# A change to a kernel

A Trainium2 kernel in raw Bass. Each change is traced through the code before it is run; then its result is given, and at the end why.

## The inputs

From the reference program:

~~~python
D_MODEL = 1024
BATCH = 1
SEQ = 512
DEPTH = 1
PLE_DIM = 256
NSA_HEADS = 8
NSA_GROUPS = 2
NSA_HPG = NSA_HEADS // NSA_GROUPS
HEAD_DIM = 64
CMP_LEN = 32
CMP_STRIDE = 16
CMP_HIDDEN = 256
SEL_LEN = 64
SEL_TOP = 16
WINDOW = 512
Q_BLOCK = 128
FORCE_SCORE = 1e4
CONV_CH = 512
CONV_WIDTH = 31
D_FF = 2816
FFN_CONV_WIDTH = 3
EPS = 1e-6
NEG = -1e30
NSA_Q = NSA_HEADS * HEAD_DIM
NSA_KV = 3 * 2 * NSA_GROUPS * HEAD_DIM
NSA_GATE = 3 * NSA_HEADS
CONV_IN = 2 * CONV_CH
MERGE = 2 * D_MODEL
N_IN = NSA_Q + NSA_KV + NSA_GATE + CONV_IN + MERGE
IN_SPLITS = (NSA_Q, NSA_Q + NSA_KV, NSA_Q + NSA_KV + NSA_GATE, NSA_Q + NSA_KV + NSA_GATE + CONV_IN)
DEPTH_2 = 2
N_MIXERS = 2
N_HEADS = 16
HEAD_DIM_2 = D_MODEL // N_HEADS
CONV_WIDTH_2 = 3
D_FF_2 = 4 * D_MODEL
N_ATTN = (DEPTH_2 + 1) // 2
N_CONV = DEPTH_2 // 2
RMS_EPS = 1e-6
NEG_INF = -1e30
_drawn_inputs = setup_inputs
def setup_inputs(seed=0):
    out = dict(first_inputs(seed))
    for name, value in second_inputs(seed + 1).items():
        if name != "x":
            out[name + "_2"] = value
    return out
def setup_inputs(seed=0):
    import zlib
    import numpy as np
    out = dict(_drawn_inputs(seed))
    spreads = {}
    factors = {'cmp_pos_k': 64.0,
     'cmp_pos_v': 8.0,
     'conv_b': 2.876,
     'conv_ln_b': 5.488,
     'b_conv_out': 3.117,
     'ffn_conv_b': 2.696,
     'g_ple': 5.619}
    for name, (base, spread) in spreads.items():
        noise = np.random.default_rng([zlib.crc32(name.encode()), seed]).standard_normal(out[name].shape)
        drawn = base * np.exp(spread * noise) if base else spread * noise
        out[name] = __import__('jax').numpy.asarray(drawn.astype(out[name].dtype))
    for name, factor in factors.items():
        out[name] = (out[name] * factor).astype(out[name].dtype)
    return out
~~~

## The kernel

This version passes the check below. Parts that the changes do not touch are left out, as marked.

~~~python
import math
from contextlib import ExitStack
import numpy as np
import concourse.bass as bass
from concourse import mybir
P = 128
S = 512
D = 1024
DC = D // P
HD = 64
NEG = -1e30
BIG = 3e38
EPS = 1e-6
RAW = 3
RING = 3
ROT = 7
NB = 7
UW = 1024
# ... lines 19 to 25 left out
QB = S // P
X_PARTS = ((0, 1), (1, 2), (2, 4), (4, 6), (6, 8))
P_OFF = (0, 128, 384, 768)
CREDIT = 2
LINE = 64
# ... lines 31 to 37 left out
    u, at = 0, {}
    def stage(name, n):
        nonlocal u
        at[name] = u
# ... lines 42 to 69 left out
    U = layout_units()
# ... lines 71 to 78 left out
    U = layout_units()
# ... lines 80 to 84 left out
    return order + [("down", parts - 1)]
def group_sizes():
# ... lines 87 to 93 stand in the diff
    for i in range(4):
        bank[U["cmp_in"] + i] = i
    for t in range(8):
        bank[glu_unit(t)] = (4, 5, 6, 0, 1, 2, 3, 0)[t]
    for n in range(4):
        bank[kv_unit(n)] = (1, 2, 3, 0)[n]
    bank[U["q0"]], bank[U["gates"]] = 2, 0
    for u in range(U["pairs"], U["mix"]):
        bank[u] = u % 2
# ... lines 103 to 105 left out
    at = 4
    for u in range(U["w_out"], U["forget"]):
        if u not in embeds:
            bank[u] = at % ROT
            at += 1
# ... lines 111 to 117 stand in the diff
            bank[u] = at % ROT
            at += 1
    before, holder = {}, {}
    for u in sorted(bank):
        before[u] = holder.get(bank[u])
# ... lines 123 to 128 left out
EARLY_IDLE = 8
LN_ADD = ((0, 1), (4, 0), (7, 3))
# ... lines 131 to 140 stand in the diff
        done[u] = ("unit_done", u + 1)
    for u0 in sorted(groups):
# ... lines 143 to 146 left out
VEC = {}
# ... lines 148 to 154 left out
def build(nc, x_in, p_in, weights, vectors, last_gain, out):
    U = layout_units()
    GROUPS = group_sizes()
    BANK, BANK_BEFORE = bank_table()
    SLOT_DONE = slot_table(GROUPS)
    with ExitStack() as ctx:
        def sb(name, shape, dt=F32, scope=ctx, whole_lines=True):
            tile = scope.enter_context(nc.sbuf_tensor(name, shape, dt))
            rest = -(-(-math.prod(shape[1:]) // 8) * 8) % LINE if whole_lines else 0
            if rest:
                scope.enter_context(nc.sbuf_tensor(name + "_rest", [P, rest], F32))
            return tile
        def sem(name):
            return ctx.enter_context(nc.semaphore(name))
# ... lines 169 to 175 left out
        with ExitStack() as sel:
            prob_s = sb("prob_s", [P, 2, 1280], scope=sel)
        sq = sb("sq", [P, 2, S])
        sq_sum = sb("sq_sum", [P, 1, S])
        T = sb("tile_a", [P, 2, S])
        T2 = sb("tile_b", [P, 2, S])
        vec = sb("vec", [P, NVEC])
        ident = sb("ident", [P, P])
        ident_r = sb("ident_r", [P, P], F32R)
        causal = sb("causal", [P, QB * P])
# ... lines 186 to 192 left out
        token = sb("token", [P, 14], whole_lines=False)
# ... lines 194 to 212 left out
        with ExitStack() as att:
# ... lines 214 to 226 left out
            prob_w = sb("prob_w", [P, 2, 1280], scope=att)
            stat = sb("stat", [P, 3, 2, QB], scope=att)
            with ExitStack() as early:
                blk_lo = sb("blk_lo", [P, 2, 16, 2 * NC1], F32R, early)
            pt_hi = sb("pt_hi", [P, 2, S], F32R, att)
            pt_lo = sb("pt_lo", [P, 2, S], F32R, att)
# ... lines 233 to 244 left out
        with ExitStack() as pl:
            E = sb("ple_e", [P, DC, S], scope=pl)
            G = sb("last_gain", [P, D], scope=pl)
            fin = sb("fin", [P, 20], scope=pl)
        with ExitStack() as fx:
            fq_hi = sb("fq_hi", [P, 2, S], F32R, fx)
# ... lines 251 to 269 stand in the diff
            c3t = sb("c3t", [P, 5, S], scope=c3)
        ps = ctx.enter_context(nc.psum_tensor("ps", [P, 8, S], F32))
        w_loaded = [sem(f"w_loaded{s}") for s in range(RAW)]
        w_hi_ready = sem("w_hi_ready")
        w_ready = sem("w_ready")
        unit_done = sem("unit_done")
        group_used = sem("group_used")
        bank_free = sem("bank_free")
        vec_loaded, p_loaded, out_stored = (sem(n) for n in ("vec_loaded", "p_loaded", "out_stored"))
        x_loaded = [sem(f"x_loaded{c}") for c in range(len(X_PARTS))]
# ... lines 280 to 288 left out
        def stage_sems(stage, *names):
            return {n: sem(f"{stage}_{n}") for n in names}
        s_glu = stage_sems("glu", "t", "sig", "pad")
        s_cmp = stage_sems("cmp", "dup", "blk", "hi", "lo", "gelu", "turned", "ghi", "glo", "out", "khi", "klo")
        s_kv = stage_sems("kv", "hi", "lo", "turned", "zero")
        s_gate = stage_sems("gate", "sig", "turned", "ready")
        s_mrg = stage_sems("merge", "sig", "conv")
        s_ln = stage_sems("ln", "sum", "mean", "cent", "sq", "acc", "var", "sd", "inv", "bc", "n", "act", "hi", "lo")
        s_mix = stage_sems("mix", "a", "b", "hi", "lo")
# ... lines 298 to 304 stand in the diff
        s_ffn = stage_sems("ffn", "tap", "conv", "t2", "gelu", "h", "hhi", "t")
        s_mlp = stage_sems("mlp", "t", "r", "s", "hi")
        s_ple = stage_sems("ple", "phi", "plo", "epe", "e", "t", "sig", "g")
        s_c3 = stage_sems("c3", "t", "zz", "z2", "tap", "y", "hi")
        s_fin = stage_sems("last", "z", "sq", "bias", "root", "inv", "turned", "g", "out")
        last_gain_loaded = sem("last_gain_loaded")
# ... lines 311 to 321 left out
        def _(sp):
# ... lines 323 to 350 left out
        def _(pool):
# ... lines 352 to 365 left out
            for g in range(2):
                cols = own[:, g * HD:(g + 1) * HD]
# ... lines 368 to 370 left out
            def low(u):
                slot = u % RING
                pool.wait_ge(w_hi_ready, u + 1)
                pool.tensor_tensor(w_lo[:, slot, :], w_raw[:, u % RAW, :], w_hi[:, slot, :].bitcast(F32),
                                   ALU.subtract).then_inc(w_ready, 1)
# ... lines 376 to 381 left out
            for half in range(2):
                cols = slice(half * UW // 2, (half + 1) * UW // 2)
# ... lines 384 to 402 stand in the diff
                    low(u)
                    u += 1
                add_squares(n, 3, 4)
                low(u)
# ... lines 407 to 418 left out
        def _(pe):
# ... lines 420 to 443 left out
            def group(u0, k0, k1, xh=xg_hi, xl=xg_lo, ready=None, tiles=None):
                size = GROUPS[u0]
                for k in range(k0, k1):
                    if ready is not None:
                        ready(k)
                    for t in range(*(tiles or (0, size))):
                        u, pos = u0 + (k * size + t) // DC, (k * size + t) % DC
                        if u == 0 and pos == 0:
                            pe.wait_ge(first_ready, 1)
                        elif pos == (DC // 2 if u == 0 else 0):
                            weights_here(u)
                        if k == 0:
                            bank_here(u0 + t)
                        wh, wl = wblock(u, pos)
                        mm = three(ps[:, BANK[u0 + t], :], wh, xh[:, k, :], wl, xl[:, k, :], k == 0, k == DC - 1)
                        if k == DC - 1:
                            mm.then_inc(unit_done, 1)
                        elif pos == DC - 1:
                            mm.then_inc(group_used, 1)
# ... lines 463 to 577 left out
            def head_scores(A, s, qi, terms):
                if s:
                    pe.wait_ge(A["peak"], 2 * s)
                n = (qi + 1) * P
                qs = slice(qi * P, n)
                for t, (a, b) in enumerate(terms):
                    for hd in range(2):
                        rows = slice(hd * HD, (hd + 1) * HD)
                        mm = pe.matmul(ps[:, 2 + hd, 0:n], a[rows, qs], b[rows, 0:n], start=t == 0, stop=t == len(terms) - 1)
                mm.then_inc(A["scores"], 1)
            def head_turn(A, y, kb, probs):
                if y:
                    pe.wait_ge(A["lo"], y)
                for hd in range(2):
                    for qi in range(kb, QB):
                        off = P_OFF[qi] + kb * P
                        mm = pe.transpose(ps[:, 4 + hd, qi * P:(qi + 1) * P], probs[:, hd, off:off + P], ident[:])
                mm.then_inc(A["turned"], 1)
# ... lines 596 to 604 left out
            def fill(n):
                for at in range(made[0], made[0] + n):
                    part(u0 + at // DC, at % DC, at % DC + 1)
                made[0] += n
# ... lines 609 to 633 left out
            def scores(j, qi):
                p, br, par = j // 2, j % 2, j // 2 % 2
                q, k = (q_hi[:, par, :], q_lo[:, par, :]), (kk_hi[:, br, :], kk_lo[:, br, :])
                if qi == 0 and br == 0:
                    pe.wait_ge(s_cs["sub"], p + 1)
                head_scores(A1, QB * j + qi, qi, ((q[0], k[0]), (q[0], k[1]), (q[1], k[0])))
            def event(b):
                return 9 * (b // 2) + 5 * (b % 2)
            def turn(b, kb):
                if kb == 0:
                    pe.wait_ge(A1["probs"], 2 * QB * (b + 1))
                head_turn(A1, event(b) + kb, kb, (prob_s, prob_w)[b % 2])
# ... lines 646 to 743 left out
            def embed_tiles(n, t0, t1):
                for t in range(t0, t1):
# ... lines 746 to 752 left out
                    for k in range(2):
# ... lines 754 to 756 left out
                        else:
                            wh, wl = (w[:, uu % RING, k * S:(k + 1) * S] for w in (w_hi, w_lo))
                            ph, pl_ = (x[:, k, m * P:(m + 1) * P] for x in (p_hi, p_lo))
# ... lines 760 to 789 left out
            ahead = FOX_AHEAD
            made = [3 * DC]
            def fill(n):
                for at in range(made[0], made[0] + n):
# ... lines 794 to 865 stand in the diff
                for kind, p in ffn_order(len(FF2_PARTS)):
                    u0 = U[f"mlp{n}_{kind}{p}"]
# ... lines 868 to 947 left out
        def _(dve):
            def scaled(u, out, done=bank_free):
                dve.wait_ge(unit_done, u + 1)
                dve.tensor_tensor(out, ps[:, BANK[u]:BANK[u] + 1, :], R[:], ALU.mult).then_inc(done, 1)
            def bank(u):
                return ps[:, BANK[u]:BANK[u] + 1, :]
            def low(out, x, hi, done):
                dve.tensor_tensor(out, x, hi.bitcast(F32), ALU.subtract).then_inc(done, 1)
# ... lines 956 to 962 left out
            def norm_inverse(n):
# ... lines 964 to 966 left out
                dve.reciprocal(rms_c[:, 1, :], rms_c[:, 0, :]).then_inc(inv_done, 1)
# ... lines 968 to 970 left out
                                         ALU.mult, ALU.subtract).then_inc(prep_lo, 1)
            dve.memset(ones[:], 1.0).then_inc(c_dve, 1)
# ... lines 973 to 980 stand in the diff
                for hd in range(2):
                    other = t[:, hd, :, :, (1 - hd) * HD:(2 - hd) * HD].rearrange("p a b c -> p (a b) c")
                    dve.tensor_scalar(other, ones[:, 0:HD].unsqueeze(1).to_broadcast([P, 2 * QB, HD]), 0.0, None,
# ... lines 984 to 1015 left out
            def blocks(kv, pos):
                for g in range(2):
                    src = kv_dup[:, 2 * kv + g, :].rearrange("p (c s) -> p s c", s=16)
                    for half in range(2):
                        o = blk[:, kv, 8 * half:8 * half + 8, g * NC1:(g + 1) * NC1]
                        at = VEC[pos] + 8 * half
# ... lines 1022 to 1091 left out
            dve.memset(token[:, 12:13], 0.0).then_inc(bank_free, 1)
            dve.wait_ge(s_cmp["khi"], 2)
            for g in range(2):
                rows = slice(g * HD, (g + 1) * HD)
                low(kc_lo[rows, 0:NC1], ps[rows, 4, g * NC1:(g + 1) * NC1], kc_hi[rows, 0:NC1], s_cmp["klo"])
            dve.wait_ge(s_cmp["khi"], 3)
# ... lines 1098 to 1122 stand in the diff
                dve.wait_ge(A["inv"], s + 1)
                for hd in range(2):
# ... lines 1125 to 1133 stand in the diff
                    query_low(counted[1])
                    counted[1] = None
                while counted[0] < n // DC:
                    at = counted[0]
# ... lines 1138 to 1150 left out
                dve.tensor_reduce(c_stat[:, 0], sc, AX.X, ALU.max).then_inc(s_cs["stat"], 1)
# ... lines 1152 to 1156 left out
                dve.tensor_reduce(c_stat[:, 1], prob_heads[p % 2], AX.X, ALU.add).then_inc(s_cs["stat"], 1)
# ... lines 1158 to 1171 left out
            def event(b):
                return 9 * (b // 2) + 5 * (b % 2)
            def out_low(p):
                dve.wait_ge(A1["ohi"], p + 1)
                low(o_lo[:, p, :], ps[:, 6, :], o_hi[:, p, :], A1["olo"])
# ... lines 1177 to 1181 left out
                dve.tensor_tensor(ln_sum[:], x, conv_acc[:, ct, :], ALU.add).then_inc(s_ln["sum"], 1)
            def ln_squares(ct):
                dve.wait_ge(s_ln["sq"], ct + 1)
                if ct == 0:
                    dve.tensor_copy(T[:, 1, :], sq[:, 0, :]).then_inc(s_ln["acc"], 1)
                else:
                    dve.wait_ge(s_ln["acc"], ct)
                    dve.tensor_tensor(T[:, 1, :], T[:, 1, :], sq[:, ct % 2, :], ALU.add).then_inc(s_ln["acc"], 1)
            acc4 = [conv_acc[:, ct, :] for ct in range(CT)]
            for j in range(9):
                p, br, b = j // 2, j % 2, j - 1
                for i in range(QB):
# ... lines 1194 to 1200 stand in the diff
                            dve.wait_ge(s_gate["ready"], 1)
                    nsa_evict(nsa_made(j, i - 1) if i else nsa_made(j - 1, QB - 1) if j else 0)
# ... lines 1203 to 1206 left out
                    if j < 8:
                        head_normalise(A1, QB * j + i, i, stat, (prob_s, prob_w)[br],
                                       lambda hd: gates[:, i, 8 * (1 + br) + 4 * hd + p:8 * (1 + br) + 4 * hd + p + 1])
                    if b >= 0:
                        if i == 0 and b % 2:
# ... lines 1212 to 1218 stand in the diff
                        cmp_peak(p + 1)
                    if (j, i) in LN_ADD:
# ... lines 1221 to 1307 left out
            def ple_gate(n, norm_n, dst):
# ... lines 1309 to 1311 left out
                def gate(m):
# ... lines 1313 to 1348 left out
            u0 = U["fox"]
            def fox_scaled(n):
# ... lines 1351 to 1357 stand in the diff
                    dve.wait_ge(A2["qkhi"], 2 * p + 1)
                    dve.scalar_tensor_tensor(fq_lo[:, par:par + 1, :], bank(u0 + n), HD ** -0.5, fq_hi[:, par:par + 1, :].bitcast(F32),
                                             ALU.mult, ALU.subtract).then_inc(bank_free, 1)
                elif which == 1:
                    dve.wait_ge(A2["qkhi"], 2 * p + 2)
                    low(fk_lo[:, par:par + 1, :], bank(u0 + n), fk_hi[:, par:par + 1, :], bank_free)
            uu = U["forget"]
            dve.wait_ge(unit_done, uu + 1)
            f0, f1, f2, f3 = (logf[:, n, :] for n in range(4))
# ... lines 1367 to 1369 left out
            dve.memset(f3, 1.0).then_inc(s_fg["dve"], 1)
            dve.wait_ge(bank_free, uu + 1)
            dve.tensor_scalar(f1, f0, vec[:, VEC["b_forget"]:VEC["b_forget"] + 1], 0.0, ALU.add, ALU.min).then_inc(s_fg["dve"], 1)
            fox_low(0)
            fox_low(1)
            fox_scaled(2)
            dve.wait_ge(s_fg["act"], 3)
# ... lines 1377 to 1436 stand in the diff
                    dve.wait_ge(squared, DC * (n - 1) + m + 1)
                    if m:
# ... lines 1439 to 1531 left out
            dve.tensor_scalar(fin[:, 8:12], fin[:, 0:4], 1.0 / D, EPS, ALU.mult, ALU.add).then_inc(s_fin["bias"], 1)
# ... lines 1533 to 1543 left out
        def _(act):
            def copy_hi(out, x, done, scale=1.0):
                act.activation(out, x, ACT.Copy, scale=scale).then_inc(done, 1)
            split = [0]
            def highs(n):
                for u in range(split[0], min(n, U["end"])):
                    if u >= RING:
                        name, count = SLOT_DONE[u - RING]
                        act.wait_ge(group_used if name == "group_used" else unit_done, count)
                    act.wait_ge(w_loaded[u % RAW], 16 * (u // RAW + 1))
                    act.activation(w_hi[:, u % RING, :], w_raw[:, u % RAW, :], ACT.Copy).then_inc(w_hi_ready, 1)
                split[0] = max(split[0], min(n, U["end"]))
# ... lines 1556 to 1620 left out
            def values_high(j):
                act.wait_ge(s_kv["turned"], j + 1)
                for hd in range(2):
                    cols = slice(hd * HD, (hd + 1) * HD)
# ... lines 1625 to 1659 left out
            for g in range(2):
                rows = slice(g * HD, (g + 1) * HD)
                copy_hi(kc_hi[rows, 0:NC1], ps[rows, 4, g * NC1:(g + 1) * NC1], s_cmp["khi"])
            act.wait_ge(s_cmp["out"], 3)
            copy_hi(vc_hi[:], ps[0:2 * NC1, 5, 0:P], s_cmp["khi"])
# ... lines 1665 to 1687 stand in the diff
                    at = counted[0]
                    counted[0] += 1
                    if at < 15 and at % 5 == 0:
# ... lines 1691 to 1693 left out
            def cmp_exps(p):
                act.wait_ge(s_cs["sub"], p + 1)
                act.activation(prob_c[:, p % 2], prob_c[:, p % 2], ACT.Exp).then_inc(s_cs["exp"], 1)
# ... lines 1697 to 1699 left out
            def event(b):
                return 9 * (b // 2) + 5 * (b % 2)
# ... lines 1702 to 1707 left out
            for j in range(9):
                p, br, b = j // 2, j % 2, j - 1
                for i in range(QB):
# ... lines 1711 to 1715 left out
                    if b >= 0:
                        if i == 0 and b % 2:
# ... lines 1718 to 1724 stand in the diff
                        for ct in (2 * i, 2 * i + 1):
                            act.wait_ge(s_ln["cent"], ct + 1)
# ... lines 1727 to 1853 left out
            def fox_high(n):
                p, which, par = n // 3, n % 3, n // 3 % 2
                highs(u0 + n + 1 + RING)
                if which < 2:
                    act.wait_ge(A2["qk"], 2 * p + which + 1)
                    copy_hi((fq_hi, fk_hi)[which][:, par:par + 1, :], bank(u0 + n), A2["qkhi"], (HD ** -0.5, 1.0)[which])
            taken(U["forget"])
            f0, f1, f2, f3 = (logf[:, n, :] for n in range(4))
            act.activation(f2, f0, ACT.Abs, bias=vec[:, VEC["b_forget"]:VEC["b_forget"] + 1]).then_inc(s_fg["act"], 1)
            act.wait_ge(s_fg["act"], 1)
            act.activation(f2, f2, ACT.Exp, scale=-1.0).then_inc(s_fg["act"], 1)
            fox_high(0)
            fox_high(1)
# ... lines 1867 to 1916 stand in the diff
                    if embed is not None and m < 4:
                        embed_tiles(embed, *((3, 5), (5, 7), (7, 8), (8, 8))[m])
# ... lines 1919 to 2001 left out
def _pack(w, rows=None, cols=None):
# ... lines 2003 to 2008 left out
    U = layout_units()
# ... lines 2010 to 2032 left out
    gate = np.zeros((D, P), f)
# ... lines 2034 to 2046 left out
    gate = np.zeros((D, P), f)
# ... lines 2048 to 2067 left out
    for u0, n in group_sizes().items():
# ... lines 2069 to 2076 left out
    for name, key in (("g_mix", "g_mix"), ("g_ffn", "g_ffn"), ("g_ple", "g_ple"), ("g_final", "g_final"), ("norm2", "norm_g_2"),
                      ("conv_b", "conv_b"), ("ln_g", "conv_ln_g"), ("ln_b", "conv_ln_b"), ("b_conv_out", "b_conv_out"),
                      ("ffn_w", "ffn_conv_w"), ("ffn_b", "ffn_conv_b"), ("conv3_w", "conv_w_2")):
# ... lines 2080 to 2107 left out
~~~

## The check

Each version is built for the chip and then run in the instruction-level simulator with its race detector on. The run must end, and the outputs must be finite and agree with the reference within bounds. A version can fail by a data race, a semaphore race, a deadlock, NaN or inf, wrong values, a read of memory that it has not written, or a refusal by the build. The simulator fills memory that was never written with NaN and refuses most reads of bytes that still belong to an earlier tile.

## Change 1, to the kernel above

~~~diff
--- before.py
+++ after.py
@@ -87,7 +87,7 @@
     U = layout_units()
     sizes = {"cmp_in": 5, "w_out": 2, "ffn_up0": 4, "forget": 4, "fox_out": 2, "mlp1_up0": 5, "conv3": 5, "conv3_out": 3,
              "mlp2_up0": 5}
-    return {**{U[stage]: n for stage, n in sizes.items()}, U["ple1"] + 2: 5}
+    return {**{U[stage]: n for stage, n in sizes.items()}, U["ple1"] + 2: 5, U["fox_out"] + 2: 2}
 def bank_table():
     U = layout_units()
     bank = {}
@@ -111,7 +111,6 @@
     bank.update(zip(range(U["forget"], U["fox"] + 3), (2, 4, 5, 6)))
     for u in range(U["fox"] + 3, U["fox_out"]):
         bank[u] = u % 2
-    bank[U["fox"] + 5] = NB
     at = 0
     for u in range(U["fox_out"], U["end"]):
         if u not in embeds:
@@ -131,10 +130,12 @@
 NSA_FILL = [((2, 2),) * 4] + [((2, 2), (2, 2), (2, 2), (2, 2, 1)), ((2, 1, 2), (2, 1), (2, 2), (2, 1))] * 4
 def nsa_made(j, i):
     return sum(sum(map(sum, phase)) for phase in NSA_FILL[:j]) + sum(map(sum, NSA_FILL[j][:i + 1]))
-FOX_AHEAD = 24
-FOX_FILL = [(2, 2, 3, 4, 2, 1, 1, 2, 1, 1, 1, 1)] * 6 + [(2, 2, 2, 3, 2, 1, 1, 1, 1, 1, 1, 1)]
-def fox_made(p, i):
-    return 3 * DC + FOX_AHEAD + sum(map(sum, FOX_FILL[:p])) + sum(FOX_FILL[p][:i + 1])
+FOX_AHEAD = 22
+FOX_FILL = [((3, 2), (2, 2), (2, 2), (2, 2))] + [((3, 3), (3, 3), (3, 2), (3, 2))] * 4 + [
+    ((3, 2), (3, 2), (3, 2), (2, 1)), ((3, 3), (3, 3), (3, 1), (1, 0)), ((3, 3), (0, 0), (0, 0), (0, 0))]
+def fox_made(j, i, first=False):
+    pieces = [n for phase in FOX_FILL[:j] for step in phase for n in step] + [n for step in FOX_FILL[j][:i] for n in step]
+    return 3 * DC + FOX_AHEAD + sum(pieces) + FOX_FILL[j][i][0] + (0 if first else FOX_FILL[j][i][1])
 def slot_table(groups):
     done, passed = {}, 0
     for u in range(layout_units()["end"]):
@@ -251,19 +252,17 @@
             fq_lo = sb("fq_lo", [P, 2, S], F32R, fx)
             fk_hi = sb("fk_hi", [P, 2, S], F32R, fx)
             fk_lo = sb("fk_lo", [P, 2, S], F32R, fx)
-            fv = sb("fv", [P, 1, S], scope=fx)
-            fv_hi = sb("fv_hi", [P, QB, P], F32R, fx)
-            fv_lo = sb("fv_lo", [P, QB, P], F32R, fx)
-            fprob = sb("fprob", [P, 2, 1280], scope=fx)
+            fv_both = sb("fv_both", [P, 2, 2, QB, P], F32R, fx)
+            fprob = sb("fprob", [P, 2, 2, 1280], scope=fx)
             fstat = sb("fstat", [P, 3, 2, QB], scope=fx)
             fpt_hi = sb("fpt_hi", [P, 2, S], F32R, fx)
             fpt_lo = sb("fpt_lo", [P, 2, S], F32R, fx)
+            gate_row = sb("gate_row", [P, 2, 1280], scope=fx)
+            fv, fo_sum, c_rows = T, T2[:, 0, :], T2[:, 1, :]
             with ExitStack() as early:
                 logf = sb("logf", [P, 4, S], scope=early)
             fo_hi = sb("fo_hi", [P, DC, S], F32R, fx)
             fo_lo = sb("fo_lo", [P, DC, S], F32R, fx)
-            c_rows = sb("c_rows", [P, S], scope=fx)
-            gate_row = sb("gate_row", [P, 2, QB, S], scope=fx)
         with ExitStack() as c3:
             cy_hi = sb("cy_hi", [P, DC, S], F32R, c3)
             cy_lo = sb("cy_lo", [P, DC, S], F32R, c3)
@@ -298,7 +297,7 @@
         att_names = ("scores", "peak", "exps", "inv", "probs", "turned", "hi", "lo", "pv", "ohi", "olo")
         A1 = stage_sems("nsa", *att_names, "q", "qhi")
         s_cs = stage_sems("cmp_att", "scores", "sub", "exp", "stat", "probs")
-        A2 = stage_sems("fox", *att_names, "qk", "qkhi", "vturned", "vhi", "vlo", "crow", "clanded")
+        A2 = stage_sems("fox", *att_names, "qk", "qkhi", "vturned", "vhi", "vlo", "crow", "clanded", "orest", "osum")
         c_stored = sem("c_stored")
         c_dram = nc.dram_tensor("c_dram", (16, S), F32, kind="Internal").ap()
         s_fg = stage_sems("forget", "dve", "act")
@@ -384,19 +383,23 @@
                 pool.wait_ge(first_hi if half == 0 else w_hi_ready, 1)
                 pool.tensor_tensor(w_lo[:, 0, cols], w_raw[:, 0, cols], w_hi[:, 0, cols].bitcast(F32),
                                    ALU.subtract).then_inc(first_ready if half == 0 else w_ready, 1)
-            def gate_rows(p):
-                own_block = gate_row[:, :, :, S - P:S].rearrange("p h q s -> p (h q) s")
-                pool.wait_ge(A2["clanded"], 64 * (p + 1))
-                pool.tensor_tensor(own_block, own_block, causal[:, S - P:S].unsqueeze(1).to_broadcast([P, 2 * QB, P]),
+            def gate_rows(p, qi):
+                own_block = gate_row[:, :, P_OFF[qi] + qi * P:P_OFF[qi] + (qi + 1) * P]
+                pool.wait_ge(A2["clanded"], 16 * (QB * p + qi + 1))
+                pool.tensor_tensor(own_block, own_block, causal[:, S - P:S].unsqueeze(1).to_broadcast([P, 2, P]),
                                    ALU.add).then_inc(A2["crow"], 1)
-            gates_after = {U["fox"] + 6: 0, **{U["fox"] + fox_made(p, 3) // DC + RING: p + 1 for p in range(7)}}
+            gates_after = {U["fox"] + 6: [(0, qi) for qi in range(QB)]}
+            for p in range(7):
+                for qi in range(QB):
+                    at = fox_made(p, qi + 1) if qi < QB - 1 else fox_made(p + 1, 0)
+                    gates_after.setdefault(U["fox"] + at // DC + RING - 1, []).append((p + 1, qi))
             u = 1
             for n, u0, embed in ((5, U["forget"], False), (7, U["mlp1_up0"], False), (9, U["ple1"] + 2, True),
                                  (11, U["conv3"], False), (13, U["mlp2_up0"], False), (15, U["ple2"] + 2, True)):
                 while u < u0 + (2 if embed else 3):
                     low(u)
-                    if u in gates_after:
-                        gate_rows(gates_after[u])
+                    for p, qi in gates_after.get(u, ()):
+                        gate_rows(p, qi)
                     u += 1
                 add_squares(n, 1, 3)
                 if embed:
@@ -794,72 +797,68 @@
                     part(u0 + at // DC, at % DC, at % DC + 1)
                 made[0] += n
             def fox_here(k):
-                pe.wait_ge(A2["olo"], CREDIT + 2 * k + 2)
-            def fill_out(k):
-                group(U["fox_out"], k, k + 1, fo_hi, fo_lo, fox_here)
+                pe.wait_ge(A2["olo"], k + 1)
+            def fill_out(which, k):
+                group(U["fox_out"] + 2 * which, k, k + 1, fo_hi, fo_lo, fox_here)
             pe.wait_ge(r_done, copies(5))
             fill(ahead)
-            def fox_pair(p):
+            def fox_scores(p, qi):
                 par = p % 2
                 q, k = (fq_hi[:, par, :], fq_lo[:, par, :]), (fk_hi[:, par, :], fk_lo[:, par, :])
-                def scores(qi):
-                    e, n = 8 * p + 2 * qi, (qi + 1) * P
-                    if e:
-                        pe.wait_ge(A2["peak"], e)
-                    qs = slice(qi * P, n)
-                    for t, (a, b) in enumerate(((q[0][:, qs], k[0]), (q[0][:, qs], k[1]), (q[1][:, qs], k[0]))):
-                        for hd in range(2):
-                            rows = slice(hd * HD, (hd + 1) * HD)
-                            mm = pe.matmul(ps[:, 2 + hd, 0:n], a[rows, :], b[rows, 0:n], start=t == 0, stop=t == 2)
-                            if t == 2:
-                                mm.then_inc(A2["scores"], 1)
-                def v_turn():
-                    pe.wait_ge(bank_free, u0 + 3 * p + 3)
-                    pe.wait_ge(A2["lo"], CREDIT + 8 * p)
-                    for tb in range(QB):
-                        mm = pe.transpose(ps[:, 4, tb * P:(tb + 1) * P], fv[:, 0, tb * P:(tb + 1) * P], ident[:])
-                    mm.then_inc(A2["vturned"], 1)
-                def turn(hd, kb):
-                    e = 8 * p + 4 * hd + kb
-                    pe.wait_ge(A2["lo"], e + 1)
-                    if kb == 0:
-                        pe.wait_ge(A2["probs"], CREDIT + 8 * p + 7 + hd)
-                    for qi in range(kb, QB):
-                        off = P_OFF[qi] + kb * P
-                        mm = pe.transpose(ps[:, 4 + kb % 2, qi * P:(qi + 1) * P], fprob[:, hd, off:off + P], ident[:])
-                    mm.then_inc(A2["turned"], 1)
-                def pv(hd, kb):
-                    pe.wait_ge(A2["lo"], 8 * p + 4 * hd + kb + 1 + CREDIT)
-                    o = ps[:, 6 + hd, kb * P:S]
-                    ph, pl = (t[:, kb % 2, kb * P:S] for t in (fpt_hi, fpt_lo))
-                    pe.matmul(o, fv_hi[:, kb, :], ph, start=kb == 0, stop=False)
-                    pe.matmul(o, fv_hi[:, kb, :], pl, start=False, stop=False)
-                    pe.matmul(o, fv_lo[:, kb, :], ph, start=False, stop=kb == QB - 1).then_inc(A2["pv"], 1)
-                def more(i):
-                    if p < 7:
-                        fill(FOX_FILL[p][i])
-                    elif i < DC - 1:
-                        fill_out(i)
-                pe.wait_ge(bank_free, u0 + 3 * p + 2)
-                scores(0); more(0)
-                scores(1); v_turn(); more(1)
-                scores(2); more(2)
-                scores(3); more(3)
-                pe.wait_ge(A2["vlo"], p + 1)
-                pe.wait_ge(A2["olo"], p * 2 + 1)
-                turn(0, 0); turn(0, 1); more(4); pv(0, 0); turn(0, 2); more(5); pv(0, 1); turn(0, 3); more(6); pv(0, 2)
-                turn(1, 0); pv(0, 3); turn(1, 1); more(7)
-                pe.wait_ge(A2["olo"], p * 2 + 2)
-                if p == 0:
-                    pe.wait_ge(bank_free, u0 + 6)
-                pv(1, 0); turn(1, 2); more(8); pv(1, 1); turn(1, 3); more(9); pv(1, 2); more(10); pv(1, 3); more(11)
-            for p in range(8):
-                fox_pair(p)
-            for _ in range(6):
-                pe.matmul(ps[:, 2, :], ident_r[:], ident_r[:].unsqueeze(1).to_broadcast([P, QB, P]), start=True, stop=True)
+                if qi == 0:
+                    pe.wait_ge(bank_free, u0 + 3 * p + 2)
+                head_scores(A2, QB * p + qi, qi, ((q[0], k[0]), (q[0], k[1]), (q[1], k[0])))
+            def fox_value_turn(p):
+                turned = ps[:, 4:6, :].rearrange("p a (b c) -> p (a b) c", c=2 * P)
+                pe.wait_ge(bank_free, u0 + 3 * p + 3)
+                for tb in range(QB):
+                    mm = pe.transpose(turned[:, tb, 0:P], fv[:, p % 2, tb * P:(tb + 1) * P], ident[:])
+                mm.then_inc(A2["vturned"], 1)
+            def fox_turn(p, kb):
+                if kb == 0:
+                    pe.wait_ge(A2["probs"], 2 * QB * (p + 1))
+                    pe.wait_ge(A2["vlo"], 2 * (p + 1))
+                head_turn(A2, QB * p + kb, kb, fprob[:, p % 2])
+            def fox_values(p, kb):
+                if kb == 0 and p:
+                    pe.wait_ge(A2["osum"], 2 * p)
+                pe.wait_ge(A2["lo"], QB * p + kb + 1)
+                for hd in range(2):
+                    o, v = ps[:, 6 + hd, kb * P:S], fv_both[:, p % 2, hd, kb, :]
+                    pe.matmul(o, v, fpt_hi[:, hd, kb * P:S], start=kb == 0, stop=False)
+                    mm = pe.matmul(o, v, fpt_lo[:, hd, kb * P:S], start=False, stop=kb == QB - 1)
+                mm.then_inc(A2["pv"], 1)
+            out_pieces = {(7, 1, 0): (0, 0), (7, 1, 1): (0, 1), (7, 2, 0): (0, 2), (7, 2, 1): (0, 3), (7, 3, 0): (0, 4), (7, 3, 1): (0, 5),
+                          (8, 0, 0): (1, 0), (8, 0, 1): (1, 1), (8, 1, 0): (1, 2), (8, 1, 1): (1, 3), (8, 2, 1): (0, 6), (8, 3, 1): (1, 4)}
+            def fox_fill(j, i, piece):
+                if j < 8:
+                    fill(FOX_FILL[j][i][piece])
+                if (j, i, piece) in out_pieces:
+                    fill_out(*out_pieces[j, i, piece])
+            for j in range(9):
+                p = j - 1
+                for i in range(QB):
+                    if j < 8:
+                        fox_scores(j, i)
+                    elif i == 0:
+                        pe.wait_ge(A2["peak"], 64)
+                    fox_fill(j, i, 0)
+                    if p >= 0:
+                        if i:
+                            fox_values(p, i - 1)
+                        elif p:
+                            fox_values(p - 1, QB - 1)
+                        fox_turn(p, i)
+                    if j < 8 and i == QB - 1:
+                        fox_value_turn(j)
+                    fox_fill(j, i, 1)
+            fox_values(7, QB - 1)
+            fill_out(1, 5)
+            fill_out(1, 6)
+            fill_out(0, 7)
+            fill_out(1, 7)
             u0 = U["fox_out"]
-            group(u0, DC - 1, DC, fo_hi, fo_lo, fox_here)
-            for u in range(u0 + GROUPS[u0], U["mlp1_up0"]):
+            for u in range(u0 + 4, U["mlp1_up0"]):
                 unit(u, fo_hi, fo_lo)
             between(6, U["mlp1_up0"], (0, 2), 10)
             def mlp(n, norm_n, prep):
@@ -973,8 +972,6 @@
             dve.memset(mean_col[:], 1.0 / D).then_inc(c_dve, 1)
             dve.memset(mean_ch[:], 1.0 / (CT * P)).then_inc(c_dve, 1)
             dve.memset(eps_col[:], EPS).then_inc(c_dve, 1)
-            for n, key in enumerate(("exps", "lo", "olo", "probs")):
-                dve.memset(token[:, n + 1:n + 2], 0.0).then_inc(A2[key], CREDIT)
             dve.memset(token[:, 9:10], 0.0).then_inc(s_mrg["sig"], CREDIT)
             dve.wait_ge(c_dve, 1)
             for t in (vv_hi, vv_lo):
@@ -1098,25 +1095,12 @@
             dve.tensor_tensor(vc_lo[:], ps[0:2 * NC1, 5, 0:P], vc_hi[:].bitcast(F32), ALU.subtract).then_inc(s_cmp["klo"], 2)
             dve.wait_ge(s_kv["lo"], 2)
             scaled(U["gates"], T[:, 0:1, :])
-            def masked_peak(A, st, pr, qi, hd, mask):
+            def head_peaks(A, s, qi, st, probs, masks):
                 n = (qi + 1) * P
-                dve.tensor_tensor_reduce(pr[:, hd, P_OFF[qi]:P_OFF[qi] + n], ps[:, 2 + hd, 0:n], mask[:, QB * P - n:], -1.0, BIG,
-                                         ALU.add, ALU.min, st[:, 0, hd, qi:qi + 1]).then_inc(A["peak"], 1)
-            def normalise(A, e, i, par, st, pr, qi, gate=None):
-                dve.wait_ge(A["exps"], e + 1 + CREDIT)
-                dve.wait_ge(A["probs"], i + CREDIT)
-                dve.reciprocal(st[:, 2, par, qi:qi + 1], st[:, 1, par, qi:qi + 1]).then_inc(A["inv"], 1)
-                dve.wait_ge(A["inv"], i + 1)
-                row = pr[:, P_OFF[qi]:P_OFF[qi] + (qi + 1) * P]
-                dve.tensor_scalar(row, row, st[:, 2, par, qi:qi + 1], gate, ALU.mult,
-                                  ALU.bypass if gate is None else ALU.mult).then_inc(A["probs"], 1)
-            def split_turned(A, e, b, pt, kb):
-                dve.wait_ge(A["hi"], e + 1)
-                low(pt[1][:, b, kb * P:S], ps[:, 4 + b, kb * P:S], pt[0][:, b, kb * P:S], A["lo"])
-            def head_peaks(A, s, qi, st, probs):
                 dve.wait_ge(A["scores"], s + 1)
                 for hd in range(2):
-                    masked_peak(A, st, probs, qi, hd, causal)
+                    dve.tensor_tensor_reduce(probs[:, hd, P_OFF[qi]:P_OFF[qi] + n], ps[:, 2 + hd, 0:n], masks[hd], -1.0, BIG,
+                                             ALU.add, ALU.min, st[:, 0, hd, qi:qi + 1]).then_inc(A["peak"], 1)
             def head_normalise(A, s, qi, st, probs, gate=None):
                 dve.wait_ge(A["exps"], 2 * s + 2)
                 dve.reciprocal(st[:, 2, :, qi:qi + 1], st[:, 1, :, qi:qi + 1]).then_inc(A["inv"], 1)
@@ -1125,9 +1109,9 @@
                     row = probs[:, hd, P_OFF[qi]:P_OFF[qi] + (qi + 1) * P]
                     dve.tensor_scalar(row, row, st[:, 2, hd, qi:qi + 1], None if gate is None else gate(hd), ALU.mult,
                                       ALU.bypass if gate is None else ALU.mult).then_inc(A["probs"], 1)
-            def head_low(A, y, kb):
+            def head_low(A, y, kb, hi, lo):
                 dve.wait_ge(A["hi"], y + 1)
-                low(pt_lo[:, :, kb * P:S], ps[:, 4:6, kb * P:S], pt_hi[:, :, kb * P:S], A["lo"])
+                low(lo[:, :, kb * P:S], ps[:, 4:6, kb * P:S], hi[:, :, kb * P:S], A["lo"])
             counted = [0, None]
             def nsa_evict(n):
                 if counted[1] is not None:
@@ -1194,7 +1178,7 @@
                     if j < 8:
                         if j == 0 and i == 0:
                             cmp_peak(0)
-                        head_peaks(A1, QB * j + i, i, stat, (prob_s, prob_w)[br])
+                        head_peaks(A1, QB * j + i, i, stat, (prob_s, prob_w)[br], 2 * [causal[:, (QB - 1 - i) * P:]])
                         if j == 0 and i == 0:
                             dve.wait_ge(s_gate["turned"], 1)
                             dve.tensor_copy(gates[:], ps[:, 4, 0:QB * 32].rearrange("p (a b) -> p a b", b=32)).then_inc(s_gate["ready"], 1)
@@ -1212,7 +1196,7 @@
                             cmp_low(b // 2)
                         elif i == 0 and b:
                             out_low(b // 2 - 1)
-                        head_low(A1, event(b) + i, i)
+                        head_low(A1, event(b) + i, i, pt_hi, pt_lo)
                     if tapped[0] < CT * CONV_TAPS:
                         taps(1)
                     if br and i == QB - 1 and j < 7:
@@ -1351,7 +1335,7 @@
                 if n % 3 < 2:
                     scaled(u0 + n, bank(u0 + n), A2["qk"])
                 else:
-                    scaled(u0 + n, fv[:])
+                    scaled(u0 + n, fv[:, n // 3 % 2:n // 3 % 2 + 1, :])
             def fox_low(n):
                 p, which, par = n // 3, n % 3, n // 3 % 2
                 if which == 0:
@@ -1377,60 +1361,52 @@
             dve.wait_ge(s_fg["dve"], 2)
             dve.tensor_tensor(f0, f2, f1, ALU.subtract).then_inc(s_fg["dve"], 1)
             dve.wait_ge(s_fg["dve"], 3)
-            dve.tensor_tensor_scan(c_rows[:], f3, f0, 0.0, ALU.mult, ALU.add).then_inc(s_fg["dve"], 1)
+            dve.tensor_tensor_scan(c_rows, f3, f0, 0.0, ALU.mult, ALU.add).then_inc(s_fg["dve"], 1)
             counted = [3, 3]
-            def fox_evict(p, i):
-                if p == 7:
-                    return
+            def fox_evict(made):
                 while counted[1] < counted[0]:
                     fox_low(counted[1])
                     counted[1] += 1
-                ended = 5 if (p, i) == (0, 0) else fox_made(p, i) // DC
-                while counted[0] < ended:
+                while counted[0] < made // DC:
                     fox_scaled(counted[0])
                     counted[0] += 1
-            def fox_pair(p):
-                e0 = 8 * p
-                def mx(qi):
-                    for hd in range(2):
-                        dve.wait_ge(A2["scores"], e0 + 2 * qi + hd + 1)
-                        masked_peak(A2, fstat, fprob, qi, hd, gate_row[:, hd, qi, :])
-                def nrm(qi):
-                    for hd in range(2):
-                        e = e0 + 2 * qi + hd
-                        normalise(A2, e, e, hd, fstat, fprob[:, hd, :], qi)
-                def lo(hd, kb):
-                    split_turned(A2, e0 + 4 * hd + kb, kb % 2, (fpt_hi, fpt_lo), kb)
-                def out_low(p, hd):
+            def fox_value_low(p):
+                turned = ps[:, 4:6, :].rearrange("p a (b c) -> p (a b) c", c=2 * P)
+                dve.wait_ge(A2["vhi"], 2 * (p + 1))
+                for hd in range(2):
+                    cols, rest = (slice(n * HD, (n + 1) * HD) for n in (hd, 1 - hd))
+                    low(fv_both[:, p % 2, hd, :, rest], turned[:, :, cols], fv_both[:, p % 2, hd, :, cols], A2["vlo"])
+            def fox_out_sum(p):
+                for hd in range(2):
                     rows = slice(hd * HD, (hd + 1) * HD)
-                    dve.wait_ge(A2["ohi"], 2 * p + hd + 1)
-                    low(fo_lo[rows, p:p + 1, :], ps[rows, 6 + hd:7 + hd, :], fo_hi[rows, p:p + 1, :], A2["olo"])
-                def evict(i):
-                    fox_evict(p, i)
-                dve.wait_ge(A2["crow"], p + 1)
-                mx(0)
-                if p:
-                    fox_evict(p - 1, 11)
-                    out_low(p - 1, 1)
-                nrm(0)
-                mx(1); evict(0); nrm(1)
-                dve.wait_ge(A2["vhi"], p + 1)
-                low(fv_lo[:], ps[:, 4, :].rearrange("p (a b) -> p a b", b=P), fv_hi[:], A2["vlo"])
-                mx(2); evict(1); nrm(2)
-                mx(3); evict(2); nrm(3)
-                evict(3)
-                lo(0, 0); lo(0, 1); evict(4); lo(0, 2); evict(5); lo(0, 3); evict(6); lo(1, 0); out_low(p, 0); lo(1, 1); evict(7)
-                lo(1, 2); evict(8); lo(1, 3); evict(9); evict(10)
-                if p == 7:
-                    out_low(7, 1)
-            while counted[0] < 5:
-                fox_scaled(counted[0])
-                counted[0] += 1
-            while counted[1] < counted[0]:
-                fox_low(counted[1])
-                counted[1] += 1
-            for p in range(8):
-                fox_pair(p)
+                    dve.wait_ge(A2["orest"], 2 * p + hd + 1)
+                    dve.tensor_tensor(fo_sum[rows, :], ps[rows, 6 + hd, :], fo_sum[rows, :], ALU.add).then_inc(A2["osum"], 1)
+            def fox_out_low(p):
+                dve.wait_ge(A2["ohi"], p + 1)
+                low(fo_lo[:, p, :], fo_sum, fo_hi[:, p, :], A2["olo"])
+            fox_evict(fox_made(0, 0) - sum(FOX_FILL[0][0]))
+            fox_evict(0)
+            for j in range(9):
+                p = j - 1
+                for i in range(QB):
+                    if j < 8:
+                        n = (i + 1) * P
+                        dve.wait_ge(A2["crow"], QB * j + i + 1)
+                        head_peaks(A2, QB * j + i, i, fstat, fprob[:, j % 2], [gate_row[:, hd, P_OFF[i]:P_OFF[i] + n] for hd in range(2)])
+                        fox_evict(fox_made(j, i) - sum(FOX_FILL[j][i]))
+                        head_normalise(A2, QB * j + i, i, fstat, fprob[:, j % 2])
+                    if p >= 0:
+                        if i == 0 and p:
+                            fox_out_sum(p - 1)
+                        head_low(A2, QB * p + i, i, fpt_hi, fpt_lo)
+                        if i == 0 and p:
+                            fox_out_low(p - 1)
+                    if j < 8 and i == QB - 1:
+                        fox_value_low(j)
+                    if j < 8:
+                        fox_evict(fox_made(j, i, True))
+            fox_out_sum(7)
+            fox_out_low(7)
             def branch_out(u0, n):
                 for m in range(DC):
                     dve.wait_ge(unit_done, u0 + m + 1)
@@ -1665,23 +1641,15 @@
             highs(U["gates"] + 1 + RING)
             taken(U["gates"])
             act.activation(ln_sum[:], T[:, 0, :], ACT.Sigmoid).then_inc(s_gate["sig"], 1)
-            def exps(A, e, par, st, pr, qi):
-                act.wait_ge(A["peak"], e + 1)
-                row = pr[:, P_OFF[qi]:P_OFF[qi] + (qi + 1) * P]
-                act.activation(row, row, ACT.Exp, scale=-1.0, bias=st[:, 0, par, qi:qi + 1],
-                               accum_out=st[:, 1, par, qi:qi + 1]).then_inc(A["exps"], 1)
-            def turned_hi(A, e, b, pt, kb):
-                act.wait_ge(A["turned"], e + 1)
-                copy_hi(pt[:, b, kb * P:S], ps[:, 4 + b, kb * P:S], A["hi"])
             def head_exps(A, s, qi, st, probs):
                 for hd in range(2):
                     act.wait_ge(A["peak"], 2 * s + hd + 1)
                     row = probs[:, hd, P_OFF[qi]:P_OFF[qi] + (qi + 1) * P]
                     act.activation(row, row, ACT.Exp, scale=-1.0, bias=st[:, 0, hd, qi:qi + 1],
                                    accum_out=st[:, 1, hd, qi:qi + 1]).then_inc(A["exps"], 1)
-            def head_high(A, y, kb):
+            def head_high(A, y, kb, hi):
                 act.wait_ge(A["turned"], y + 1)
-                copy_hi(pt_hi[:, :, kb * P:S], ps[:, 4:6, kb * P:S], A["hi"])
+                copy_hi(hi[:, :, kb * P:S], ps[:, 4:6, kb * P:S], A["hi"])
             counted = [0]
             def nsa_evict(n):
                 while counted[0] < n // DC:
@@ -1718,7 +1686,7 @@
                             cmp_high(b // 2)
                         elif i == 0 and b:
                             out_high(b // 2 - 1)
-                        head_high(A1, event(b) + i, i)
+                        head_high(A1, event(b) + i, i, pt_hi)
                     if br and i == QB - 1 and j < 7:
                         cmp_exps(p + 1)
                     if j == 8 and i < 2:
@@ -1867,50 +1835,60 @@
             act.wait_ge(s_fg["act"], 2)
             act.activation(f2, f2, ACT.Ln, bias=ones[:, 0:1]).then_inc(s_fg["act"], 1)
             fox_high(2)
-            def gates_to_rows(p):
-                for qi in range(QB):
-                    n = (qi + 1) * P
-                    act.dma_start(gate_row[:, :, qi, S - n:S], c_dram[2 * p:2 * p + 2, 0:n].unsqueeze(0).to_broadcast([P, 2, n])).then_inc(
-                        A2["clanded"], 16)
+            def gates_to_rows(p, qi):
+                n = (qi + 1) * P
+                act.dma_start(gate_row[:, :, P_OFF[qi]:P_OFF[qi] + n], c_dram[2 * p:2 * p + 2, 0:n].unsqueeze(0).to_broadcast([P, 2, n])).then_inc(
+                    A2["clanded"], 16)
             act.wait_ge(s_fg["dve"], 4)
             act.dma_start(c_dram, c_rows[0:16, :]).then_inc(c_stored, 16)
             highs(u0 + 7)
             act.wait_ge(c_stored, 16)
-            gates_to_rows(0)
+            for qi in range(QB):
+                gates_to_rows(0, qi)
             split_up_to = [3]
-            def fox_evict(p, i):
-                if p == 7:
-                    return
-                while split_up_to[0] < fox_made(p, i) // DC:
+            def fox_evict(made):
+                while split_up_to[0] < made // DC:
                     fox_high(split_up_to[0])
                     split_up_to[0] += 1
-            def fox_pair(p):
-                e0 = p * 8
-                def ex(qi):
-                    for hd in range(2):
-                        exps(A2, e0 + 2 * qi + hd, hd, fstat, fprob[:, hd, :], qi)
-                def hi(hd, kb):
-                    turned_hi(A2, e0 + (4 * hd + kb), kb % 2, fpt_hi, kb)
-                def out_hi(hd):
-                    rows = slice(hd * HD, (hd + 1) * HD)
-                    act.wait_ge(A2["pv"], e0 + 4 * (hd + 1))
-                    copy_hi(fo_hi[rows, p:p + 1, :], ps[rows, 6 + hd:7 + hd, :], A2["ohi"])
-                def evict(i):
-                    fox_evict(p, i)
-                ex(0); ex(1); evict(0)
+            def fox_value_high(p):
+                turned = ps[:, 4:6, :].rearrange("p a (b c) -> p (a b) c", c=2 * P)
                 act.wait_ge(A2["vturned"], p + 1)
-                copy_hi(fv_hi[:], ps[:, 4, :].rearrange("p (a b) -> p a b", b=P), A2["vhi"])
-                ex(2); evict(1); ex(3)
-                if p < 7:
-                    gates_to_rows(p + 1)
-                evict(2); evict(3)
-                hi(0, 0); hi(0, 1); evict(4); hi(0, 2); evict(5); hi(0, 3); evict(6); hi(1, 0); out_hi(0); hi(1, 1); evict(7)
-                hi(1, 2); evict(8); hi(1, 3); evict(9); evict(10); out_hi(1); evict(11)
-            while split_up_to[0] < (3 * DC + FOX_AHEAD) // DC:
-                fox_high(split_up_to[0])
-                split_up_to[0] += 1
-            for p in range(8):
-                fox_pair(p)
+                for hd in range(2):
+                    cols = slice(hd * HD, (hd + 1) * HD)
+                    copy_hi(fv_both[:, p % 2, hd, :, cols], turned[:, :, cols], A2["vhi"])
+            def fox_out_rest(p):
+                act.wait_ge(A2["pv"], QB * (p + 1))
+                act.wait_ge(A2["olo"], p)
+                for hd in range(2):
+                    rows, other = (slice(n * HD, (n + 1) * HD) for n in (hd, 1 - hd))
+                    act.activation(fo_sum[rows, :], ps[other, 6 + hd, :], ACT.Copy).then_inc(A2["orest"], 1)
+            def fox_out_high(p):
+                act.wait_ge(A2["osum"], 2 * (p + 1))
+                copy_hi(fo_hi[:, p, :], fo_sum, A2["ohi"])
+            fox_evict(fox_made(0, 0) - sum(FOX_FILL[0][0]))
+            for j in range(9):
+                p = j - 1
+                for i in range(QB):
+                    if j < 8:
+                        head_exps(A2, QB * j + i, i, fstat, fprob[:, j % 2])
+                        if j < 7:
+                            gates_to_rows(j + 1, i)
+                        fox_evict(fox_made(j, i) - sum(FOX_FILL[j][i]))
+                    elif i == 1:
+                        highs(U["fox_out"] + 4)
+                    if p >= 0:
+                        if i == 0 and p:
+                            fox_out_rest(p - 1)
+                    if j < 8 and i == QB - 1:
+                        fox_value_high(j)
+                    if p >= 0:
+                        head_high(A2, QB * p + i, i, fpt_hi)
+                        if i == 0 and p:
+                            fox_out_high(p - 1)
+                    if j < 8:
+                        fox_evict(fox_made(j, i, True))
+            fox_out_rest(7)
+            fox_out_high(7)
             def post(k, n, u0, layer, which, embed=None):
                 def made(m):
                     act.wait_ge(post_x, DC * k + m + 1)
~~~

### Trace

1. Hunks in order.
- `group_sizes`: `fox_out+2` becomes a second group of 2.
- `bank_table`: `fox+5` moves from bank 7 to `u % 2`.
- `FOX_FILL`/`fox_made`: pieces per (phase, step, half); `FOX_AHEAD` is 22.
- Tiles: `fv_both`, two-phase `fprob`, packed `gate_row` [P,2,1280]; `fv`=T, `fo_sum` and `c_rows` in T2.
- Semaphores `orest`, `osum` added; `CREDIT` memsets for A2 removed.
- Pool: `gate_rows(p, qi)`, wait on `clanded` per qi.
- PE: phases j=0..8, banks 2-3 scores, 4-5 turns, 6-7 values, out pieces.
- DVE and ACT: peaks with masks, value split, out sum, evictions, one gate DMA per (p, qi).

2. Piece totals. 24+22=46 before the loop. The rows of `FOX_FILL` sum to 17, 4×22, 18, 17 and 6, so 146. 46+146=192=24·8, hence every fox unit is finished at (7,0). `fox_out` pieces start at (7,1,0), after it.

3. Out groups. Banks are 0,1 for the first pair and 2,3 for the second. Do banks 2,3 collide with the scores? The second group starts at (8,0,0), after `pe.wait_ge(A2["peak"], 64)`, and 32 score events at two peaks each give 64. `fox_here(k)` needs `olo` k+1: at (7,3,1) it is 6, and `fox_out_low(5)` runs at (7,0); at (8,0,0) onwards at most 7, from (8,0). The last pieces need 8, after `fox_out_low(7)`. Unit completions stay in order: (0,7) comes before (1,7).

4. Values. `fv_both[.., hd, :, cols]` holds high parts and `rest` holds low parts of the same head. The product leaves the low sum on the other 64 partitions. `fox_out_rest` copies `ps[other, 6+hd]` to `fo_sum[rows]`, and DVE adds `ps[rows, 6+hd]`: one PSUM input, one SBUF input. Both halves of `fv_both` are written before `fox_turn(p,0)`, which waits `vlo` 2(p+1). The arithmetic is right.

5. Does `fox_value_turn(j)` overwrite banks 4-5 while (p,3) is still being read? It writes columns 0:128 and 256:384 of each bank; turn 3 wrote 384:512. For the bank clash, ACT runs `fox_value_high(j)`, which waits `vturned` j+1, before `head_high(p,3)`, and `head_low` follows `hi`. So the PE write has finished before those reads.

6. Reuse of `fpt_hi`: `head_high(p,0)` follows `fox_out_rest(p-1)`, which waits `pv` 4p, so the preceding `fox_values(p-1,3)` has read it. Reuse of `fo_sum`: `act.wait_ge(A2["olo"], p)`. Reuse of banks 6-7: `pe.wait_ge(A2["osum"], 2 * p)`. These close.

7. Gate rows, reuse side. `gates_to_rows(j+1,i)` follows `head_exps(j,i)`, which waits both peaks, the last readers of those columns. The write is ordered after the reads.

8. Gate rows, landing side. The old code waited `64 * (p + 1)`, the total of all four DMAs, and the next four were issued only after peaks that depend on that wait. Now `for qi in range(QB): gates_to_rows(0, qi)` issues four DMAs in a row, each adding 16 to the one semaphore `clanded`. Pool after `low(fox+6)` waits `16 * (QB * p + qi + 1)`: 16, 32, 48, 64. Is 16 proof that the qi=0 DMA landed? All four are in flight with nothing between them. The Trainium skill's DMA page says a DMA runs on up to 16 engines that finish independently, and that when two in-flight DMAs share a semaphore, increments of the later one can fill the count of the earlier. Thus 16 can be made of parts of DMAs 0 to 3.

9. Does a later line order the DMAs? In a middle trip, ACT issues (j+1,0) after `head_exps(j,0)` and (j+1,1) after `head_exps(j,1)`; the second does not depend on the landing of the first. Pool waits 16·(4(j+1)+1) for the first. Nothing on ACT waits for `clanded`. So the wait is ambiguous in steady state too, and Pool's add on `own_block` and DVE's peak can take bytes before they land. By contrast `w_loaded[u % RAW]` and `x_loaded[c]` are one semaphore per slot or part. This is a semaphore race on every schedule.

10. Q tiles, double-buffered by `par`. Unit 6 is q for p=2, par 0, the same half that `fox_scores(0, 3)` reads. Unit 6 ends at piece 56. Pieces: 46, (0,0) gives 51, (0,1) gives 55, (0,2) first half gives 57. So unit 6 ends on PE before `fox_scores(0,3)` is issued. ACT at the end of (0,2) calls `fox_evict(fox_made(0, 2, True))` = 57, 57//8=7, hence `fox_high(6)`, whose copy waits `qk` 5 from DVE's `scaled(6)`, which also runs at the end of (0,2). It writes `fq_hi[:, 0]`. `fox_scores(0,3)` waits `peak` 6 and signals `scores` 4; ACT awaits neither that nor a later peak first. That is an unordered write against a read.

11. Is the middle safe? Unit 9 ends at 80: 63, 69, 75, then 78 at (1,2,0), 80 at (1,2,1). The eviction with 80 comes at (1,3), after `head_peaks` and `head_exps` for that step, so the scores are complete there. Only phase 0 slips among these two.

12. `fv`=T reuse: unit 3p+2 ends at 24(p+1), for p=2 at 72, and `fox_value_turn(0)` is issued at 46+13+2=61, before it in PE order. Closed.

13. Pool cycle? (7,3) is keyed at 192//8+2=26, whose high part comes from `fox_high(23)` at (7,1), while `crow` 32 is first needed at (7,3). No cycle. Space: removed 34 KiB, added 38 KiB per partition; the total is left out.

14. Ranking. Two faults remain: the shared `clanded` count, met at the first gate rows, before unit 6 is finished; and the `fq_hi` overwrite against scores (0,3), met a little later. The first has different increments able to meet one wait, so the forecast is a semaphore race, with a data race as the alternative should the detector take same-queue DMAs as ordered.

Verdict before the run: it fails with a semaphore race (chance of passing: 7 in 100).

### Result

The version failed with a semaphore race.

~~~text
SemaphoreRace: Pool (I-1120) waits for semaphore $210 fox_clanded >= 16, which can be met by Activation (I-17090) (incremented it to 16) and also by Activation (I-17093) (incremented it to 64): on hardware the wait may pass after either.
~~~

## Trying a fix

Step 8 found it: I-1120 is Pool's wait for 16 in `gate_rows(0, 0)`, and I-17090 and I-17093 (count 64) are the `gates_to_rows` DMAs of phase 0, qi 0 and 3. ACT must await each landing. Step 10's `fq_hi` slip is mended too.

~~~diff
--- before.py
+++ after.py
@@ -1825,4 +1825,6 @@
                 if which < 2:
                     act.wait_ge(A2["qk"], 2 * p + which + 1)
+                    if p > 1:
+                        act.wait_ge(A2["peak"], 2 * QB * (p - 1))
                     copy_hi((fq_hi, fk_hi)[which][:, par:par + 1, :], bank(u0 + n), A2["qkhi"], (HD ** -0.5, 1.0)[which])
             taken(U["forget"])
@@ -1838,4 +1840,6 @@
             def gates_to_rows(p, qi):
                 n = (qi + 1) * P
+                if p or qi:
+                    act.wait_ge(A2["clanded"], 16 * (QB * p + qi))
                 act.dma_start(gate_row[:, :, P_OFF[qi]:P_OFF[qi] + n], c_dram[2 * p:2 * p + 2, 0:n].unsqueeze(0).to_broadcast([P, 2, n])).then_inc(
                     A2["clanded"], 16)
~~~

Only one gate DMA is in flight, so later increments follow those that Pool's wait counts. `fox_high(6)` waits for peak 8, hence for scores (0,3). Neither wait closes a cycle: phase 0's rows are already issued, and `highs` runs before the peak wait. No semaphore or space is added. The left-out lines and a further fault hidden behind the first remain the risk. Chance of passing: 76 in 100.

The patched version passed the check.

The pass confirms both added waits together; no run tested the `peak` wait alone, and the patched version was not run on a chip. The wait in `gates_to_rows` cures the race but adds more order than needed: each gate DMA waits for the one before, so their overlap is given up. "ACT must await each landing" is too strong, since one semaphore per `qi` would also close the race.

## Why change 1 failed

On a DMA semaphore the wait of one count needs every increment that it does not count to be ordered after the wait, or after the increments that it does count. The rule follows from the message and from the Trainium skill's DMA page, by which in-flight DMAs that share a semaphore can fill each other's count. Before the change Pool waited for the whole batch, `64 * (p + 1)`, and the next batch was issued after peaks that depend on that wait. A chip could be harmed too: by that page the add could touch rows that have not landed (not run).

The trace in hindsight. The forecast was right. Steps 8 and 9 decided it, for phase 0 and for the later phases.

Step 10's second fault is supported by recount: 46, 51, 55, 57 puts the end of unit 6 (56) inside (0,2,0), so `fox_high(6)` could write `fq_hi` while `fox_scores(0, 3)` reads it. No run shows this alone. The patched version orders it: for p = 2 `fox_high` waits for `peak` 8, which the scores of (0,3) precede. Step 13 left the space total open because lines are left out; the failing version was built and reached the simulator, and the patch adds no tile.

To carry over. When one batch wait on a DMA semaphore is split into waits per transfer, check that each increment that a wait does not count is ordered after that wait or after the increments that it counts. When an overlap schedule is renumbered, recount which piece ends each unit against the last read of the buffer half that the unit overwrites.
